# A change to a kernel

A Trainium2 kernel in Tile. Each change is traced through the code before it is run; then its result is given, and at the end why.

## The inputs

From the reference program:

~~~python
D_MODEL = 1024
BATCH = 1
SEQ = 1024
DEPTH = 1
MEM_LEN = 256
MIX_W = 512
N_BRANCH = 3
S5_GROUP_CH = 16
S5_GROUPS = MIX_W // S5_GROUP_CH
S5_STATE = 64
GLA_HEADS = 4
GLA_DK = 64
GLA_DV = 128
GLA_GATE_RANK = 16
GLA_TAU = 16.0
GLA_CHUNK = 64
ATT_GROUPS = ((128, 1), (512, 4), (2048, 16))
ATT_HEADS_PER_GROUP = 4
N_ATT_HEADS = ATT_HEADS_PER_GROUP * len(ATT_GROUPS)
ATT_HEAD_DIM = MIX_W // ATT_HEADS_PER_GROUP
ATT_BLOCK = 128
ALIBI_MAX_EXP = 8.0
X_HEADS = 4
X_HEAD_DIM = D_MODEL // X_HEADS
D_FF = 4 * D_MODEL
RMS_EPS = 1e-6
PROJ_WIDTHS = (MIX_W,
               GLA_HEADS * GLA_DK,
               GLA_HEADS * GLA_DK,
               GLA_HEADS * GLA_DV,
               GLA_GATE_RANK,
               GLA_HEADS * GLA_DV,
               N_ATT_HEADS * ATT_HEAD_DIM,
               N_ATT_HEADS * ATT_HEAD_DIM,
               N_ATT_HEADS * ATT_HEAD_DIM,
               N_BRANCH * D_MODEL)
D_IN = sum(PROJ_WIDTHS)
~~~

The reference program's inputs, by name, type and shape:

~~~text
x: float32 [1, 1024, 1024]
mem: float32 [1, 256, 1024]
g_mix: float32 [1, 1024]
w_in: float32 [1, 1024, 9744]
s5_a_re: float32 [1, 32, 64]
s5_a_im: float32 [1, 32, 64]
s5_log_step: float32 [1, 32]
s5_b_re: float32 [1, 32, 64, 16]
s5_b_im: float32 [1, 32, 64, 16]
s5_c_re: float32 [1, 32, 16, 64]
s5_c_im: float32 [1, 32, 16, 64]
s5_d: float32 [1, 512]
w_glu: float32 [1, 512, 512]
b_glu: float32 [1, 512]
w_gla_gate: float32 [1, 16, 256]
b_gla_gate: float32 [1, 256]
g_gla_out: float32 [1, 128]
w_branch: float32 [1, 3, 512, 1024]
w_out: float32 [1, 1024, 1024]
g_mem: float32 [1024]
g_cross: float32 [1, 1024]
w_xq: float32 [1, 1024, 1024]
w_xkv: float32 [1, 1024, 2048]
w_xo: float32 [1, 1024, 1024]
g_mlp: float32 [1, 1024]
w_up: float32 [1, 1024, 4096]
w_down: float32 [1, 4096, 1024]
g_final: float32 [1024]
~~~

## The kernel

This version passes the check below. Parts that the changes do not touch are left out, as marked.

~~~python
import math
from contextlib import ExitStack
import numpy as np
import concourse.bass as bass
import concourse.tile as tile
from concourse import mybir
F32 = mybir.dt.float32
F32R = mybir.dt.float32r
U8 = mybir.dt.uint8
AF = mybir.ActivationFunctionType
ALU = mybir.AluOpType
AX = mybir.AxisListType
PSUM = bass.MemoryType.PSUM
DRAM = bass.MemoryType.DRAM
P = 128
# ... lines 16 to 26 left out
NCH = SEQ // L5
# ... lines 28 to 40 left out
RATE = {"s5prep": 0.5, "s5a": 1.05, "gprep": 0.7, "gla": 1.0, "s5b": 1.0, "att": 0.75, "merge": 0.75, "tail": 1.5, "loadx": 0.1, "cross": 1.9, "cross2": 2.0, "norm1": 0.8, "norm2": 1.8, "roots": 1.0, "fin": 1.6, "yb": 0.8, "combine": 0.6, "combine2": 1.2, "refill": 1.0}
# ... lines 42 to 49 left out
class Sides:
    def __init__(self):
        self.live = []
    def add(self, gen, rate):
        s = [gen, rate, 0.0]
        self.live.append(s)
        return s
    def tick(self, w=1.0):
        for s in list(self.live):
            s[2] += s[1] * w
            while s[2] >= 1.0 and s in self.live:
                s[2] -= 1.0
                self._step(s)
    def _step(self, s):
        try:
            next(s[0])
        except StopIteration:
            self.live.remove(s)
    def finish(self, s):
        while s in self.live:
            self._step(s)
def body(tc, I, out):
    nc = tc.nc
    PE, V, S, G, SP = nc.tensor, nc.vector, nc.scalar, nc.gpsimd, nc.sync
# ... lines 74 to 92 left out
    def mtile(shape):
        return T(pm, shape, "m")
    def qtile(shape):
        return T(pq, shape, "q")
    def tt(eng, o, a, b, op):
        return eng.tensor_tensor(out=o, in0=a, in1=b, op=op)
    def mul(o, a, b, eng=None):
        return tt(eng or V, o, a, b, ALU.mult)
    def add(o, a, b, eng=None):
        return tt(eng or V, o, a, b, ALU.add)
    def sub(o, a, b, eng=None):
        return tt(eng or V, o, a, b, ALU.subtract)
    def ts(o, a, s1, op0, s2=None, op1=None, eng=None):
        kw = {} if op1 is None else dict(op1=op1)
        return (eng or V).tensor_scalar(out=o, in0=a, scalar1=s1, scalar2=s2, op0=op0, **kw)
    def stt(o, a, s, b, op0, op1):
        return V.scalar_tensor_tensor(out=o, in0=a, scalar=s, in1=b, op0=op0, op1=op1)
    def act(o, a, f, **kw):
        return S.activation(o, a, f, **kw)
    def f(ap):
        return ap.bitcast(F32)
    def split(hi, lo, src):
        S.copy(hi, src)
        sub(lo, src, f(hi))
    def mm(o, l, r, start=True, stop=True, on_top=False):
        PE.matmul(o, l, r, start=start, stop=stop, skip_group_check=on_top)
    npool, close_n = open_pool("n0", side="right")
    xs = []
    def p0_x(t, q):
        x = T(npool, [P, KD, P], "x", bufs=4)
        q.dma_start(x, I["x"][t])
        xs.append(x)
# ... lines 125 to 128 left out
    S.dma_start(ident, I["c_ident"])
# ... lines 130 to 146 left out
    A_hi = T(slot, [P, KD * SEQ], "A_hi", F32R)
    A_lo = T(slot, [P, KD * SEQ], "A_lo", F32R)
    H = [a.rearrange("p (k n) -> p k n", k=KD) for a in (A_hi, A_lo)]
    H2 = [a.rearrange("p (h k n) -> p h k n", h=2, k=KD) for a in (A_hi, A_lo)]
    sides = Sides()
    state = {}
    blocks, gains = [], []
    def plan(src, g=None):
        src = src if isinstance(src, list) else [src]
# ... lines 156 to 163 stand in the diff
    def kp(ap):
        return ap.rearrange("(k p) c -> p k c", p=P)
    w_in = I["w_in"]
    def win(c0, n=256):
        plan(kp(w_in[:, c0:c0 + n]), 0)
    for j in range(2):
        win(C_LR + 264 * j, 264)
    for c in (C_U, C_U + 256, C_GQ, C_GK):
        win(c)
    for i, (n, j) in enumerate(GATES_EARLY):
# ... lines 174 to 204 left out
    for j in range(4 * NC7, NB):
        plan(kp(I["w_down"][256 * j:256 * (j + 1), :]))
    HB = 1056
    class Stream:
        def __init__(self):
            self.i = 0
            self.behind = []
            self.n_load = 0
            self.raw = []
# ... lines 214 to 220 stand in the diff
                    p0_x(1, SP)
                self.load()
            self.begin(0)
        def load(self):
            i, half = divmod(self.n_load, 2)
            self.n_load += 1
            if i >= len(blocks):
                return
            src = blocks[i][half]
            k, c = src[0].shape[1], sum(x.shape[2] for x in src)
            r = T(wp, [P, HB], "raw", bufs=3)
            v = r[:, :k * c].rearrange("p (k c) -> p k c", k=k)
            a = 0
            for x in src:
                SP.dma_start(v[:, :, a:a + x.shape[2]], x)
                a += x.shape[2]
            self.raw.append(r)
        def begin(self, i):
            if i >= len(blocks):
# ... lines 240 to 245 stand in the diff
            src = blocks[i][0]
            k, c = 2 * src[0].shape[1], sum(x.shape[2] for x in src)
            hi = T(wp, [P, 2 * HB], "whi", F32R, bufs=2)
            lo = T(wp, [P, 2 * HB], "wlo", F32R, bufs=2)
            self.hl[i] = (hi, lo, k, c)
            n = k * c
            for q in range(4):
                self.todo.append((hi[:, q * n // 4:(q + 1) * n // 4], lo[:, q * n // 4:(q + 1) * n // 4], q, n // 4, gains[i], k // 4))
        def flush(self):
            while self.behind:
                self.behind.pop(0)()
        def tick(self):
            if self.todo:
                late, self.behind = self.behind, []
                hi, lo, q, n, g, nk = self.todo.pop(0)
                raw = self.raw[0][:, q % 2 * n:q % 2 * n + n]
                if g is None:
                    S.copy(hi, raw)
                    self.behind.append(lambda: sub(lo, raw, f(hi)))
                else:
                    for k in range(nk):
                        c = slice(k * n // nk, (k + 1) * n // nk)
                        gk = gv[:, g, nk * q + k:nk * q + k + 1]
                        act(hi[:, c], raw[:, c], AF.Copy, scale=gk)
                        self.behind.append(lambda c=c, gk=gk: stt(lo[:, c], raw[:, c], gk, f(hi[:, c]), ALU.mult, ALU.subtract))
                        if self.i < 3:
                            self.flush()
                if q % 2:
                    self.raw.pop(0)
                    self.behind.append(self.load)
                for fn in late:
                    fn()
                if self.i < 3 or not self.todo:
                    self.flush()
                return
            if self.n_lo < len(self.queue7):
                self.tick7()
            elif self.queue7 and self.done >= self.n_lo - 4 and self.i < len(blocks) and not isinstance(gains[self.i], tuple) and self.i not in self.hl:
                self.begin(self.i)
# ... lines 285 to 291 stand in the diff
                self.left[i][x] -= 1
                if self.left[i][x] == 0:
                    self.load()
        def tick7(self):
            if self.n_lo < self.n_hi:
                n = self.n_lo
                self.n_lo += 1
# ... lines 299 to 322 stand in the diff
            else:
                if len(self.held) > 3:
                    if self.n_lo <= self.queue7.index(self.held[0]):
                        return
# ... lines 327 to 333 stand in the diff
            elif x == 6:
                sub(out, self.sums[i, 5], self.quarter(i, 0, 0), eng=G)
# ... lines 336 to 355 stand in the diff
            while self.todo:
                self.tick()
            if i not in self.hl:
                self.begin(i)
                while self.todo:
                    self.tick()
            if ahead:
                self.begin(i + 1)
            hi, lo, k, c = self.hl.pop(i)
            return [x[:, :k * c].rearrange("p (k c) -> p k c", k=k) for x in (hi, lo)]
    ws = Stream()
    clock = [0.0, 0]
    TICK = 1280.0
    late = []
    def defer(fn, n=1):
        late.append((clock[1] + n, fn))
    def flush():
        while late:
            late.pop(0)[1]()
    def spend(ns):
        clock[0] += ns
        while clock[0] >= TICK:
            clock[0] -= TICK
            clock[1] += 1
            while late and late[0][0] <= clock[1]:
                late.pop(0)[1]()
            if clock[1] % 2 == 0:
                ws.tick()
            sides.tick()
    def gemm(ps, lhs, rhs, K, first=True, last=True):
        for k in range(K):
# ... lines 387 to 392 left out
            mm(ps, lh, rh, start=(first and k == 0), stop=False)
            mm(ps, lh, rl, start=False, stop=False)
            mm(ps, ll, rh, start=False, stop=(last and k == K - 1))
            if k < K - 1:
                spend(3 * ns)
        clock[0] += 3 * ns
    def both(fn):
        return lambda k: (fn(0, k), fn(1, k))
    def rstd(r, ss, n, width):
        ts(r, ss, 1.0 / n, ALU.mult, EPS, ALU.add, eng=G)
        tt(G, r, r, mhalf[:, :width], ALU.pow)
    SCN = 1.0 / 32
    def root_a(dst, cols):
        ps = qtile([P, 16])[:, :len(cols)]
        for i, a in enumerate(cols):
            for n, c in enumerate(a if isinstance(a, list) else [a]):
                mm(ps[:, i:i + 1], c, ones[:, 0:1], start=(n == 0), stop=(not isinstance(a, list) or n == len(a) - 1))
        ts(dst, ps, EPS, ALU.add)
        tt(G, dst, dst, mhalf[:, :len(cols)], ALU.pow)
    def diag(r, place=None):
        n = r.shape[1]
        dg = (T(ev, [P, 512], "e1", bufs=2) if place is None else T(place, [P, 512], "dg"))[:, :n * P]
# ... lines 415 to 417 left out
    def spread(dg):
        ps = qtile([P, dg.shape[1]])
        mm(ps, ones, dg)
# ... lines 421 to 424 left out
        V.tensor_reduce(out=dst, in_=sq.rearrange("p k n -> p n k"), op=ALU.add, axis=AX.X)
# ... lines 426 to 430 left out
    def cp(o, a):
        alt[0] ^= 1
        if alt[0]:
            S.copy(o, a)
        else:
            V.tensor_copy(o, a)
    def cps(o, a, c):
# ... lines 438 to 440 left out
        else:
            ts(o, a, c, ALU.mult)
# ... lines 443 to 460 left out
    def r_evac(j, t, ps):
        c0, n = (16, 248) if j == 0 else (0, 264)
        d0 = 0 if j == 0 else 248
        if j == 0:
            ts(LR[:, t, :], ps[:, 0:16], RSC[:, t:t + 1], ALU.mult)
        sg = T(ev, [P, 512], "e1", bufs=2)[:, :n]
        act(sg, ps[:, c0:c0 + n], AF.Sigmoid, scale=RSC[:, t:t + 1])
        rg = T(ev, [P, 512], "e2", bufs=2)[:, :n]
        stt(rg, ps[:, c0:c0 + n], RSC[:, t:t + 1], sg, ALU.mult, ALU.mult)
        a = 0
        while a < n:
            b = min(n, a + P - (d0 + a) % P)
            o = (d0 + a) % P
            mul(rg[:, a:b], rg[:, a:b], gob[:, o:o + b - a], eng=G)
            a = b
        SP.dma_start(RG_d[:, t, d0:d0 + n], rg)
    rho = T(cst, [P, 16], "rho")
    def s5a(p, prm):
        N = 16
# ... lines 480 to 497 left out
        ts(n_, th, 1.0 / (2 * math.pi), ALU.mult, MAGIC, ALU.add)
        ts(n_, n_, MAGIC, ALU.subtract)
        stt(a_, n_, -PI2[0], th, ALU.mult, ALU.add)
        stt(a_, n_, -PI2[1], a_, ALU.mult, ALU.add)
        stt(a_, n_, -PI2[2], a_, ALU.mult, ALU.add)
# ... lines 503 to 507 left out
        ts(b_, b_, -1.0, ALU.mult, math.pi / 2, ALU.add)
# ... lines 509 to 524 left out
        sub(ci, x1, x2)
# ... lines 526 to 528 left out
        def cmul(dst, a, b, n):
# ... lines 530 to 533 left out
            t1, t2 = tmp1[:, :, :n], tmp2[:, :, :n]
            mul(t1, PWr[:, :, s1], br)
            mul(t2, PWi[:, :, s1], bi)
            sub(PWr[:, :, d], t1, t2)
            mul(t1, PWr[:, :, s1], bi)
            mul(t2, PWi[:, :, s1], br)
            add(PWi[:, :, d], t1, t2)
# ... lines 541 to 545 left out
        t1 = T(p, [P, N, 16], "wt1")
# ... lines 547 to 549 left out
        mul(t1, Bi, cib)
        sub(Wr, Wr, t1)
        mul(Wi, Bi, crb)
        mul(t1, Br, cib)
        add(Wi, Wi, t1)
# ... lines 555 to 563 left out
        for _ in range(3):
            mul(r2c, rc, rc)
            mul(r2s, rs, rs)
            sub(r2c, r2c, r2s)
            mul(r2s, rc, rs)
            V.tensor_copy(rc, r2c)
            ts(rs, r2s, 2.0, ALU.mult)
        yield
        sd_s5a[1] = RATE["s5a"]
        Kpad = T(p, [32, 4, 240], "Kpad")
        G.memset(Kpad[:, :, 0:112], 0.0)
        for qd in range(4):
# ... lines 576 to 586 left out
            sub(Gr, Gr, gt)
# ... lines 588 to 594 left out
            for g_, nm in ((Gr, "GTr"), (Gi, "GTi")):
                ps = qtile([P, 4, P])
# ... lines 597 to 599 left out
                S.copy(t, ps)
# ... lines 601 to 611 left out
            sub(CLr, CLr, ct)
# ... lines 613 to 617 left out
            stt(fl(CLi), fl(CLi), -1.0, fl(ct), ALU.mult, ALU.subtract)
# ... lines 619 to 622 left out
            ps = qtile([32, 4, P])
            for j in range(4):
                mm(ps[:, j, :], Bdr[:, j0 + j, :], CLr[:, j, 0:8, :].rearrange("p t c -> p (t c)"), stop=False)
                mm(ps[:, j, :], Bdi[:, j0 + j, :], CLi[:, j, 0:8, :].rearrange("p t c -> p (t c)"), start=False)
            yield
            add(Kpad[:, :, 112:128], ps[:, :, 0:16], D0[:, js, :])
            S.copy(Kpad[:, :, 128:240], ps[:, :, 16:128])
# ... lines 630 to 641 left out
            while n < NCH:
# ... lines 643 to 647 left out
                sub(ctab[:, :, d], ctab[:, :, d], x1[:, :, :n])
# ... lines 649 to 660 left out
    def late_loads():
# ... lines 662 to 676 left out
        for i, nm in enumerate(("s5_b_re", "s5_b_im", "s5_c_re", "s5_c_im")):
# ... lines 678 to 680 left out
    wps = mtile([P, 512])
    for i in range(N_WARM):
        mm(wps[:, :P], ones, ones)
    def p1_gemm(t, j, i):
        w = w01[j]
        ps = (mtile if i is None or i % 2 else qtile)([P, 264])
# ... lines 687 to 691 left out
        if i is None or i == len(gemms) - 1:
# ... lines 693 to 696 left out
    ws.tick()
    tile_split(H, xs[0], 0, (1,))
    ws.tick()
    p0_x(2, SP)
    p0_x(3, SP)
    ws.tick()
    ws.tick()
    p0_b(1)
    p0_a(0)
    w01 = [ws.next()]
    next(lload)
    def roots(pieces, got, need, wait=2, place=None):
        for pi, (a, b) in enumerate(pieces):
            while got["in"] < need + pi:
                yield
            for _ in range(wait if need else 0):
                yield
            if need:
                r4 = T(ev, [P, 4], "rs4", bufs=3)[:, :(b - a) // P]
                root_a(r4, [RSB[:, t:t + P] for t in range(a, b, P)])
                yield
            else:
                r4 = RSC[:, a // P:b // P]
            dg = diag(r4, place)
            for _ in range(wait if place is None else 5):
                yield
            ps = spread(dg)
            yield
            S.copy(RSB[:, a:b], ps)
    HALVES = [(0, 512), (512, 1024)]
# ... lines 727 to 731 left out
    def at(i, k, fn, t):
        plan1.setdefault((max(i, 0), k), []).append((fn, t))
    for t in range(NT):
        c = gemms.index((t, 0))
# ... lines 736 to 788 left out
    def s5b(p, GH):
# ... lines 790 to 807 left out
        for qd in range(4):
# ... lines 809 to 842 left out
            c_, s_ = ctab[:, :, 1:NCH], stab[:, :, 1:NCH]
# ... lines 844 to 868 left out
            for q in range(2):
# ... lines 870 to 872 left out
                hi, lo = (g_.rearrange("p (c t) -> p t c", t=L5)[:, 4 * q:4 * q + 4, :] for g_ in gh)
# ... lines 874 to 916 left out
        gla_st.update(eEnd=eEnd, Sts=Sts, Qt=Qt, ready=True)
    def gla(p, B, GQ, GK, GV):
# ... lines 919 to 922 left out
        def tpair(tp, base):
# ... lines 924 to 936 left out
            def e1():
                mul(s["Qe"], s["Qe"], q_)
                act(s["Ke"], s["Ke"], AF.Exp, scale=1.0 / 16)
            def e2():
# ... lines 941 to 998 left out
            def outp(t, o0):
# ... lines 1000 to 1013 left out
                def ob():
# ... lines 1015 to 1020 left out
                    st = r["st"] = T(ev, [P, 8], "gst", bufs=2)
# ... lines 1022 to 1035 left out
                def of():
                    hi = T(ev, [P, 4, P], "e1", F32R, bufs=2)
                    lo = T(ev, [P, 4, P], "e2", F32R, bufs=2)
# ... lines 1039 to 1048 left out
        ev_list.sort(key=lambda e: (e[0], e[1]))
        now = 0
        for tick, _, fn in ev_list:
# ... lines 1052 to 1088 left out
        while any(x in sides.live for x in sd_gla):
# ... lines 1090 to 1109 left out
        act(sg, ps, AF.Sigmoid, bias=bgl[:, fi:fi + 1])
# ... lines 1111 to 1136 left out
        for i, ((n, j, Y, src, dst, before), fi, h) in enumerate(seq):
# ... lines 1138 to 1174 left out
    def att(ip, g, h, q, k, v, O, st):
# ... lines 1176 to 1183 left out
        def stA(h, b):
            first = (b % sub_b) == 0
# ... lines 1186 to 1234 left out
    def merge(ip, O):
# ... lines 1236 to 1239 left out
        for g in range(3):
            d = DIL[g]
            L = T(opool, [16, 2, P], f"L{g}")
            src = ST_d[ip][g].rearrange("(h w b) n -> h w (b n)", h=2, w=2)
# ... lines 1244 to 1254 left out
        N = [16, P]
# ... lines 1256 to 1267 left out
        for g in range(3):
            sub(nn(nm[g], g), nn(mn, g), nv(g, 0))
# ... lines 1270 to 1286 left out
        def wload(u):
            h, c = units[u]
            wbs[u] = []
            for g in range(3):
                w = T(opool, [P, 256], f"wb{g}", bufs=4)
                SP.dma_start(w, W_d[ip][g][h * 8 + 2 * c:h * 8 + 2 * c + 2, :].rearrange("a n -> (a n)").partition_broadcast(P))
                wbs[u].append(w)
# ... lines 1294 to 1297 left out
        for u, (h, c) in enumerate(units):
            if u + 3 < len(units):
                wload(u + 3)
            wb = wbs.pop(u)
            sl = slice(c * 256, (c + 1) * 256)
            ya = T(ev, [P, 2, 256], "e2", bufs=2)
# ... lines 1304 to 1315 left out
    def v_columns(v, d):
        n = 512 // d
        def turn(fi, h, e):
            if d == 4:
                ps = qtile([P, 4, P])
# ... lines 1321 to 1324 left out
            for q in range(2):
                ps = qtile([64, 4, P])
# ... lines 1327 to 1329 left out
        def evac(fi, h, ps):
# ... lines 1331 to 1333 left out
            defer(lambda: turn(fi, h, e), 2)
        fmH(ws.next(), evac)
# ... lines 1336 to 1340 left out
    for ip in range(2):
        Os_prev, Os = Os, []
        for g in range(3):
            d = DIL[g]
            st = T(apool, [P, 2, 2, 8], "st", bufs=2)
            def qk_block(h):
# ... lines 1347 to 1349 left out
                biases.append(bias)
                qk = T(apool, [P, 2, SEQ], "qk", bufs=2)
                def fn(fi, h, ps):
# ... lines 1353 to 1361 left out
                    else:
                        stt(o, i_, QS, rb, ALU.mult, ALU.mult)
                fmH(ws.next(), fn)
                return qk
            qk = qk_block(0)
            if prev is not None:
                sides.finish(prev)
                if g == 0:
                    sd_mg = sides.add(merge(ip - 1, Os_prev), RATE["merge"])
            v = T(apool, [P, NT, 256], "av")
            if g == 0:
                tm(ws.next(), lambda b, ps: cps(v[:, b, :], ps, RSC[:, b:b + 1]), lambda x, k, b: H[x][:, k, b * P:(b + 1) * P])
            else:
                v_columns(v, d)
            if sd_mg is not None and g > 0:
                sides.finish(sd_mg)
            O = T(o0pool if g == 0 else opool, [P, 2, SEQ], f"O{g}", bufs=2 if g == 0 else 1)
            Os.append(O)
            if g == 0:
                O0s.append(O)
            prev = sides.add(att(ip, g, 0, qk[:, 0, :], qk[:, 1, :], v, O, st), RATE["att"])
            qk = qk_block(1)
            sides.finish(prev)
            prev = sides.add(att(ip, g, 1, qk[:, 0, :], qk[:, 1, :], v, O, st), RATE["att"])
    prev[1] = 1.1
    def load_x(X):
        for t in range(NT):
            S.dma_start(X[:, t], I["x"][t])
            yield
    def p4():
        while prev in sides.live:
# ... lines 1393 to 1396 left out
        state["sd_x"] = sides.add(load_x(X), RATE["loadx"])
# ... lines 1398 to 1409 left out
    sd_mg = sides.add(p4(), RATE["tail"])
    for j in (1, 2, 3):
        fmH(ws.next(), gate_evac(2, j))
    while "YC" not in state:
        sides._step(sd_mg)
    YC, X, close_y, close_x = (state[x] for x in ("YC", "X", "close_y", "close_x"))
    def m_src(j):
        def src(fi, h):
# ... lines 1418 to 1420 left out
        return src
    def dst2(j):
        def dst(fi, h, ps, lg, m):
            mul(lg, ps, lg)
            add(m, lg, m, eng=G)
            defer(lambda: split(H2[0][:, h, 4 * j + fi, :], H2[1][:, h, 4 * j + fi, :], m), DEF2)
# ... lines 1427 to 1430 left out
    sides.finish(sd_mg)
    sides.finish(state["sd_x"])
# ... lines 1433 to 1443 left out
    def mem_norm():
# ... lines 1445 to 1456 left out
        S.copy(RSM, spread(dg))
    sd_mem = sides.add(mem_norm(), 0.2)
    def tn(ap):
        return ap.rearrange("p (t n) -> p t n", n=P)
    def residual(a, b, d, ps):
        c = X[:, a // P:b // P, d, :]
        add(c, c, tn(ps))
        if d == 0:
            act(tn(RSB[:, a:b]), c, AF.Square, scale=SCN)
            return
        q = T(ev, [P, 512], "e2", bufs=2)[:, :b - a]
        act(tn(q), c, AF.Square, scale=SCN)
        add(RSB[:, a:b], RSB[:, a:b], q, eng=G)
    def res_gemm(nb, pieces, rhs, last, ready=None):
        for j in range(nb):
            w = ws.next()
            for pi, (a, b) in enumerate(pieces):
                for fi in range(2):
                    if j == 0 and ready is not None:
                        ready(pi, fi)
                    ps = mtile([P, b - a])
                    gemm(ps, both(lambda x, k: w[x][:, k, fi * P:(fi + 1) * P]), both(lambda x, k: rhs(x, k, pi)), KD)
                    residual(a, b, 2 * j + fi, ps)
                last(j - nb + 1, pi)
    def xsplit(got, need):
        for h in range(2):
            for d in range(KD):
                while got["in"] < need(h, d):
                    yield
                c = X[:, 4 * h:4 * h + 4, d, :]
                hi, lo = (tn(x[:, h, d, :]) for x in H2)
                split(hi, lo, c)
# ... lines 1489 to 1491 left out
    sd_n1 = [sides.add(roots(HALVES, got1, 1), RATE["roots"]), sides.add(xsplit(got1, lambda h, d: h + 1), RATE["norm1"])]
# ... lines 1493 to 1495 left out
    res_gemm(4, HALVES, lambda x, k, pi: H2[x][:, pi, k, :], last_w_out)
    sides.finish(sd_mem)
    for j in range(4):
        fm(ws.next(), lambda fi, h, ps: mul(KT[j // 2][:, 2 * (j % 2) + fi, :], ps, RSM), lambda x, k, h: MT[x][:, k, :], nh=1, width=MEM)
    for j in range(4):
        tm(ws.next(), lambda t, ps: cps(VM[t][:, 256 * j:256 * (j + 1)], ps, RCM[:, t:t + 1]),
           lambda x, k, t: MT[x][:, k, t * P:(t + 1) * P], nt=2)
    close_m()
    for x in sd_n1:
        sides.finish(x)
# ... lines 1506 to 1510 left out
    cross = {"done": 0}
    def cross_attention():
# ... lines 1513 to 1522 left out
        def qsplit(u):
# ... lines 1524 to 1527 left out
            hi, lo = t[:, 0], t[:, 1]
            q = QX[p // 2][:, 2 * h:2 * h + 2, p % 2 * 256:(p % 2 + 1) * 256]
            S.copy(hi, q)
            sub(lo, q, f(hi), eng=G)
            qs[u] = (hi, lo)
        def cA(u):
            p, h = units[u]
            qh, ql = qs.pop(u)
            ps = qtile([P, 2, MEM])
            for t in range(2):
                for i in range(2):
                    a = slice(t * P, (t + 1) * P)
                    kh, kl = (x[:, 2 * h + i, :] for x in KS)
                    mm(ps[:, t, :], qh[:, i, a], kh, start=(i == 0), stop=False)
                    mm(ps[:, t, :], qh[:, i, a], kl, start=False, stop=False)
                    mm(ps[:, t, :], ql[:, i, a], kh, start=False, stop=(i == 1))
            sc[u] = ps
        def cS(u):
            ps = sc[u]
            st = T(ev, [P, 4, 2], "cst", bufs=4)
            V.tensor_reduce(out=st[:, 0, :], in_=ps, op=ALU.max, axis=AX.X)
            ts(st[:, 1, :], st[:, 0, :], -SC, ALU.mult)
            sc[u] = ps, st
        def cE(u):
            ps, st = sc.pop(u)
            pr = T(ev, [P, 2, MEM], "e3", bufs=2) if u % 3 == 2 else prs[:, u % 3]
            for t in range(2):
                act(pr[:, t, :], ps[:, t, :], AF.Exp, scale=SC, bias=st[:, 1, t:t + 1], accum_out=st[:, 2, t:t + 1])
            pr_[u] = pr, st
        def cS2(u):
            pr, st = pr_[u]
            V.reciprocal(st[:, 3, :], st[:, 2, :])
            for t in range(2):
                ts(pr[:, t, :], pr[:, t, :], st[:, 3, t:t + 1], ALU.mult)
        def cB(u):
            pr, _ = pr_.pop(u)
            ps = qtile([P, 2, 256])
# ... lines 1565 to 1567 left out
            pt_[u] = [T(ev, [P, 2, 256], nm, F32R, bufs=n) for nm, n in (("e2", 2), ("e1", 2))]
            split(*pt_[u], ps)
        def cC(u):
            p, h = units[u]
            ph, pl = pt_.pop(u)
            po = qtile([P, 2, 256])
            for dd in range(2):
                for i in range(2):
                    vh, vl = (x[:, i, h * 256 + dd * P:h * 256 + (dd + 1) * P] for x in VS)
                    mm(po[:, dd, :], vh, ph[:, i, :], start=(i == 0), stop=False)
                    mm(po[:, dd, :], vh, pl[:, i, :], start=False, stop=False)
                    mm(po[:, dd, :], vl, ph[:, i, :], start=False, stop=(i == 1))
            po_[u] = po
        def cD(u):
            p, h = units[u]
            po = po_.pop(u)
# ... lines 1584 to 1586 left out
            else:
                if h == 0:
                    OX.append(T(cpool, [P, 2, 8, 256], f"qx{p - 2}", F32R))
                o = [OX[p - 2][:, x, k, :] for x in range(2)]
            split(*o, po)
            if h == 3:
                cross["done"] = p + 1
# ... lines 1594 to 1624 left out
    def begin_cross():
        cross["side"] = sides.add(cross_attention(), RATE["cross"])
    for j in range(4):
        fm(ws.next(), lambda fi, h, ps: mul(QX[h][:, 2 * j + fi, :], ps, RSB[:, h * 512:(h + 1) * 512]),
           lambda x, k, h: H2[x][:, h, k, :], mid=begin_cross if j == 3 else None)
    def ready(pi, fi):
        cross["side"][1] = RATE["cross2"]
        while cross["done"] < (2, 3, 4)[pi]:
            sides._step(cross["side"])
    mis, close_mis = open_pool("mis", side="right")
    ws.pool7 = mis
    ng = T(cst, [P, 4], "ng")
    ts(ng, gv[:, 3, 0:4], -1.0, ALU.mult)
    BQ = {i: [a[:, n * 2048:(n + 1) * 2048] for a in (A_hi, A_lo)] for n, i in enumerate((1, 5, 2, 6))}
    def bq(i, k):
# ... lines 1640 to 1646 stand in the diff
        def gk(k):
            return gv[:, 3, k:k + 1]
        def x(h, d):
            return X[:, 4 * h:4 * h + 4, d, :]
        lag = []
        def behind(fn, *key):
            while lag:
                lag.pop(0)()
            if fn:
                lag.append(fn)
            for x in key:
                lag.append(lambda: filled.update({x: True}))
        def gsplit(i, k, src, g, *key):
            hi, lo = (tn(y) for y in bq(i, k))
            act(hi, src, AF.Copy, scale=g)
            behind(lambda: stt(lo, src, g, f(hi), ALU.mult, ALU.subtract), *key)
        def part(i, k, y, eng, *key):
# ... lines 1664 to 1678 stand in the diff
        for k in range(4):
            gsplit(1, k, x(0, k), gk(k))
            y = half1(k)
            yield
            t1.append(msb())
            stt(tn(t1[k]), x(0, k), ng[:, k:k + 1], tn(y), ALU.mult, ALU.add)
# ... lines 1685 to 1690 stand in the diff
        for k in range(4):
            gsplit(2, k, x(0, k + 4), gk(k + 4), *((2,) if k == 3 else ()))
            yield
        for k in range(2):
            t2(k)
            yield
# ... lines 1697 to 1723 stand in the diff
            got2["in"] = 1 + (pi == 2)
            got2["free"] = True
    res_gemm(4, THIRDS, lambda x, k, pi: OX[pi - 1][:, x, k, :] if pi else H2[x][:, 1, k, :], last_xo, ready)
    close_c()
    close_kv()
    fpool, close_f = open_pool("ffn")
    for n, i in enumerate((7, 4, 3)):
        BQ[i] = [T(fpool, [P, 2048], f"b{n}{x}", F32R) for x in range(2)]
    got2["end"] = True
    ACT_d = T(dr, [NC7, 7, 4, P, 512], "ACT_d")
    ACR_d = T(dr, [NB - 4 * NC7, 2, 2, P, 512], "ACR_d")
    fills, loads, pend = [], [], []
    def refill():
# ... lines 1737 to 1743 stand in the diff
        while len(loads) < 5 and len(loads) < len(fills):
            r = T(mis, [P, 512], "dg") if filled["r"] % 5 == 4 else msb()
            filled["r"] += 1
            SP.dma_start(r, fills[len(loads)][2])
            loads.append(r)
        if not fills or fills[0][0] > ws.done:
            return moved
        _, key, _, (hi, lo) = fills.pop(0)
        r = loads.pop(0)
        S.copy(hi, r)
        pend.append((hi, lo, r, key, filled["n"]))
        filled["n"] += 1
        return True
    def refilling():
        while True:
            refill()
# ... lines 1760 to 1800 stand in the diff
            SP.dma_start(ACT_d[c, i - 1, n], src)
        def put2(fi, h, src):
            if whole:
                SP.dma_start(ACR_d[n, fi, h], src)
# ... lines 1805 to 1873 stand in the diff
        def to(h, d, eng=None):
            x = X[:, 4 * h:4 * h + 4, d, :]
            return lambda t: add(x, x, tn(t), eng=eng)
        def got_6(b):
            if c == 0:
                U[m] = msb(("e1", "e2")[m // 2])
                S.copy(U[m], b)
            else:
                add(U[m], U[m], b)
        def got_1(a):
# ... lines 1884 to 1891 stand in the diff
        eng.dma_start(out[t][:, k, :], X[:, t, k, :])
    def fin(a, b, ss, quick):
        n = (b - a) // P
        for _ in range(0 if quick else 3):
            yield
        r4 = T(ev, [P, 4], "rs4", bufs=3)[:, :n]
        root_a(r4, [[x[:, t:t + P] for x in ss] for t in range(0, b - a, P)])
        for _ in range(2):
            yield
        dg = diag(r4)
        yield
        ps = spread(dg)
        yield
        if quick:
            S.copy(RSB[:, b - P:b], ps[:, b - a - P:])
        for t in range(n):
            for q in range(0, KD, 4):
# ... lines 1909 to 1912 left out
                store(a // P + t, q, 4, (SP, S)[q // 4] if quick else SP)
                yield
    def down(js, pieces, final):
        ac, w = [acts.pop(j) for j in js], [ws.next()]
        for a, b in pieces:
            group = 4 if len(js) > 1 and a == 0 else 1
            for d0 in range(0, KD, group):
                pss = [qtile([P, b - a]) for _ in range(group)]
                for i in range(len(js)):
                    for x in range(group):
                        d = d0 + x
                        gemm(pss[x], both(lambda x, k: w[i][x][:, k, d * P:(d + 1) * P]),
                             both(lambda x, k: ac[i][x][:, k, a:b]), 2, i == 0, i == len(js) - 1)
                        if i < len(w) < len(js):
                            w.append(ws.next(ahead=False))
                for x in range(group):
                    final(a, b, d0 + x, pss[x])
    def to_x(a, b, d, ps):
        c = X[:, a // P:b // P, d, :]
        add(c, c, tn(ps))
    def to_out(a, b, d, ps):
        c = X[:, a // P:b // P, d, :]
        add(c, c, tn(ps))
        q = RSB[:, a:b] if d == 0 else T(ev, [P, 512], "e3", bufs=2)[:, :b - a]
        act(tn(q), c, AF.Square, scale=SCN)
        if 0 < d < KD - 1:
            add(RSB[:, a:b], RSB[:, a:b], q, eng=G)
        act(c, c, AF.Copy, scale=gv[:, 4, d:d + 1])
        if d == KD - 2 and b == SEQ:
            for x in list(sides.live):
                sides.finish(x)
        if d == KD - 1:
            g = fin(a, b, [RSB[:, a:b], q], b == SEQ)
            if b < SEQ:
                sides.add(g, RATE["fin"])
                return
# ... lines 1949 to 1955 stand in the diff
                for k in range(4):
                    fills.append((n0 + p_ + 1, (c, i), ACT_d[c, i - 1, k], bq(i, k)))
            return
        for n in range(NB - 4 * NC7):
            acts[4 * NC7 + n] = a = [x.rearrange("p (f n) -> p f n", f=2) for x in BQ[ORD[n]]]
            for fi in range(2):
                for h in range(2):
                    fills.append((n0 + n + 1, ("tail", n), ACR_d[n, fi, h], [x[:, fi, h * 512:(h + 1) * 512] for x in a]))
    sd_f = None
    for j in range(NB):
        if j == NB - 1:
            flush()
            refills(j, False)
            sd_f = sides.add(refilling(), RATE["refill"])
# ... lines 1970 to 1976 left out
    for j in range(4 * NC7, NB - 2):
        need(("tail", j - 4 * NC7))
        down([j], HALVES, to_x)
    for j in range(NB - 2, NB):
        need(("tail", j - 4 * NC7))
    sides.live.remove(sd_f)
# ... lines 1983 to 1987 left out
def _consts():
    i = np.arange(P)
    lm = np.zeros((P, 7, 64), np.float32)
    for li, h in enumerate(LEVELS):
# ... lines 1992 to 2011 left out
def _layout(inp):
# ... lines 2013 to 2027 left out
    sq.update(_consts())
# ... lines 2029 to 2042 left out
~~~

## The check

Each version is built for the chip and then run in the instruction-level simulator with its race detector on. The run must end, and the outputs must be finite and agree with the reference within bounds. A version can fail by a data race, a semaphore race, a deadlock, NaN or inf, wrong values, a read of memory that it has not written, or a refusal by the build. The simulator fills memory that was never written with NaN and refuses most reads of bytes that still belong to an earlier tile. Tile gives a tile its slot at its first write; tiles of one tag take their slots in the order in which the code first writes them, while other ready work may be reordered; a deadlock over slots is found when the kernel is built.

## Change 1, to the kernel above

~~~diff
--- before.py
+++ after.py
@@ -156,8 +156,9 @@
         k = src[0].shape[1] // 2
         blocks.append([[x[:, i * k:(i + 1) * k, :] for x in src] for i in range(2)])
         gains.append(g)
-    ORD0, ORD = (1, 5, 2, 3, 6, 7, 4), (6, 1, 7, 5, 2, 4, 3)
-    SUMS = {ORD0: ((5, 0), (6, 1), (3, 1), (7, 3)), ORD: ((5, -2), (6, -1), (7, 1), (3, 5))}
+    ORD0, ORD = (1, 2, 8, 4), (6, 1, 7, 5, 2, 4, 3)
+    SUMS = {ORD0: (), ORD: ((5, -2), (6, -1), (7, 1), (3, 5))}
+    QUARTER = {1: (0, 0), 2: (1, 0), 4: (1, 1), 8: (0, 1)}
     def plan7(a, b):
         blocks.append([[a], [b]])
         gains.append(ORD0 if ORD0 not in gains else ORD)
@@ -214,7 +215,7 @@
             self.hl = {}
             self.todo = []
             self.sums, self.n_hi, self.n_lo, self.done, self.started = {}, 0, 0, 0, False
-            self.queue7, self.sum_queue, self.parts, self.pair = [], [], {}, None
+            self.queue7, self.sum_queue, self.parts, self.pair, self.starts = [], [], {}, None, set()
             self.rows, self.left, self.held, self.n_sum = {}, {}, [], 0
             for x in range(3):
                 if x == 2:
@@ -240,6 +241,7 @@
                 return
             if isinstance(gains[i], tuple):
                 n0, q = len(self.queue7), gains[i]
+                self.starts.add(n0)
                 self.queue7 += [(i, x) for x in q]
                 self.sum_queue += [(i, x, n0 + due) for x, due in SUMS[q]]
                 return
@@ -285,7 +287,7 @@
         def quarter(self, i, half, m):
             if i not in self.rows:
                 self.rows[i] = [self.raw.pop(0), self.raw.pop(0)]
-                self.left[i] = [4, 4]
+                self.left[i] = [4, 4] if gains[i] == ORD else [2, 2]
             return self.rows[i][half][:, :4 * 256].rearrange("p (k c) -> p k c", k=4)[:, :, m * P:(m + 1) * P]
         def used(self, i, *halves):
             for x in halves:
@@ -299,24 +301,24 @@
                 hi, lo, src = self.parts[n]
                 sub(lo, src, f(hi))
                 i, x = self.queue7[n]
-                if x in (1, 2, 4):
-                    self.used(i, 0 if x == 1 else 1)
+                if x in QUARTER:
+                    self.used(i, QUARTER[x][0])
             n = self.n_hi
             free = n // 4 == 0 or (self.started and self.done >= 4 * (n // 4 - 1))
             if n < len(self.queue7) and free:
                 i, x = self.queue7[n]
-                if x in (1, 2, 4) or (i, x) in self.sums:
+                if x in QUARTER or (i, x) in self.sums:
                     if n % 4 == 0:
                         self.pair = [T(wp, [P, 2 * HB], nm, F32R, bufs=2) for nm in ("whi", "wlo")]
                     hi, lo = (y[:, n % 4 * 512:(n % 4 + 1) * 512].rearrange("p (k c) -> p k c", k=4) for y in self.pair)
-                    src = self.sums[i, x] if (i, x) in self.sums else self.quarter(i, x > 1, x == 4)
+                    src = self.sums[i, x] if (i, x) in self.sums else self.quarter(i, *QUARTER[x])
                     S.copy(hi, src)
                     self.parts[n] = (hi, lo, src)
                     self.n_hi += 1
             if not self.sum_queue or self.sum_queue[0][2] > self.n_hi:
                 return
             i, x, _ = self.sum_queue[0]
-            if x == 3 and self.queue7.index((i, 6)) < self.queue7.index((i, 3)):
+            if x == 3:
                 if self.n_lo <= self.queue7.index((i, 6)):
                     return
                 out = self.sums[i, 6]
@@ -327,7 +329,7 @@
                     self.held.pop(0)
                 out = T(*(ev, [P, 512], "e3") if self.n_sum % 2 else (self.pool7, [P, 512], "s7"), bufs=2).rearrange("p (k c) -> p k c", k=4)
                 self.n_sum += 1
-                self.held.append((i, max((6, 3), key=lambda y: self.queue7.index((i, y))) if x == 6 else x))
+                self.held.append((i, 3 if x == 6 else x))
             self.sum_queue.pop(0)
             if x == 5:
                 add(out, self.quarter(i, 0, 1), self.quarter(i, 1, 1), eng=G)
@@ -336,20 +338,26 @@
             elif x == 7:
                 sub(out, self.quarter(i, 0, 0), self.quarter(i, 0, 1), eng=G)
             else:
-                sub(out, self.quarter(i, 1, 0), self.sums[i, 6], eng=G)
+                sub(out, self.quarter(i, 1, 0), out, eng=G)
             self.sums[i, x] = out
             self.used(i, *{5: (0, 1), 6: (0,), 7: (0,), 3: (1,)}[x])
-        def product(self):
+        def part(self, n):
             self.started = True
-            if self.done % 7 == 0:
+            if n in self.starts:
+                self.starts.discard(n)
                 self.i += 1
                 if self.i < len(blocks) and isinstance(gains[self.i], tuple):
                     self.begin(self.i)
-            while self.n_lo <= self.done:
+            while self.n_lo <= n:
                 before = (self.n_lo, self.n_hi, len(self.sum_queue))
                 self.tick7()
                 assert before != (self.n_lo, self.n_hi, len(self.sum_queue)), before
-            return self.parts.pop(self.done)[:2]
+            return self.parts[n][:2]
+        def end(self):
+            self.parts.pop(self.done)
+            self.done += 1
+            if self.todo:
+                self.tick()
         def next(self, ahead=True):
             i = self.i
             self.i += 1
@@ -1640,7 +1648,7 @@
         return [x[:, k * 512:(k + 1) * 512] for x in BQ[i]]
     def msb(tag="fm"):
         return T(mis, [P, 512], "fm", bufs=4) if tag == "fm" else T(ev, [P, 512], tag, bufs=2)
-    got2 = {"in": 0, "j": 0, "free": False, "end": False}
+    got2 = {"in": 0, "j": 0, "free": False, "end": False, "first": False}
     sd_n2 = []
     filled = {"n": 0, "r": 0}
     def combine():
@@ -1664,15 +1672,13 @@
             hi, lo = bq(i, k)
             S.copy(hi, y)
             behind(lambda: sub(lo, y, f(hi), eng=eng), *key)
-        def half1(k, tag="e1"):
-            y = msb(tag)
+        def half1(k):
+            y = msb("e1")
             act(tn(y), x(1, k), AF.Copy, scale=gk(k))
             return y
         def t2(k, *key):
-            z = msb("e2")
-            stt(tn(z), x(1, k + 4), gk(k + 4), tn(t1[k]), ALU.mult, ALU.subtract)
-            stt(tn(t1[k]), x(0, k + 4), gk(k + 4), tn(z), ALU.mult, ALU.subtract)
-            part(6, k, z, V, *key)
+            stt(tn(t1[k]), x(1, k + 4), gk(k + 4), tn(t1[k]), ALU.mult, ALU.subtract)
+            part(6, k, t1[k], V, *key)
         while got2["j"] < 2:
             yield
         t1 = []
@@ -1685,6 +1691,7 @@
             part(5, k, t1[k], V)
             yield
         behind(None)
+        filled[1] = filled[5] = True
         while not got2["free"]:
             yield
         sd_c[1] = RATE["combine2"]
@@ -1697,27 +1704,34 @@
         while not got2["end"]:
             yield
         for k in range(4):
+            gsplit(4, k, x(1, k), gk(k), *(("B12",) if k == 3 else ()))
+            yield
+        for k in range(4):
             gsplit(3, k, x(1, k + 4), gk(k + 4), *((3,) if k == 3 else ()))
             yield
         for k in range(2, 4):
             t2(k, *((6,) if k == 3 else ()))
             if k == 3:
-                y = half1(0, "e2")
+                y = half1(0)
             yield
         for k in range(4):
             stt(tn(y), x(1, k + 4), gk(k + 4), tn(y), ALU.mult, ALU.subtract)
             part(7, k, y, V, *((7,) if k == 3 else ()))
             if k < 3:
-                y = half1(k + 1, "e2")
+                y = half1(k + 1)
+            yield
+        behind(None)
+        while not got2["first"]:
             yield
         for k in range(4):
+            stt(tn(t1[k]), x(0, k + 4), gk(k + 4), tn(t1[k]), ALU.mult, ALU.subtract)
             part(4, k, t1[k], V, *((4,) if k == 3 else ()))
             yield
         behind(None)
     sd_c = sides.add(combine(), RATE["combine"])
     def last_xo(j, pi):
         if j == -1 and pi == 2:
-            sd_n2.append(sides.add(roots(HALVES, got2, 1, 2, mis), RATE["roots"]))
+            sd_n2.extend(sides.add(roots(HALVES[h:h + 1], got2, h + 1, 2, mis), RATE["roots"]) for h in range(2))
         if pi == 2:
             got2["j"] = j + 4
         if j == 0:
@@ -1737,7 +1751,7 @@
         moved = False
         if pend:
             hi, lo, r, key, n = pend.pop()
-            sub(lo, r, f(hi), eng=G if n % 3 == 2 else V)
+            sub(lo, r, f(hi), eng=G if n % 5 == 4 else V)
             if not fills or fills[0][1] != key:
                 filled[key] = True
             moved = True
@@ -1760,41 +1774,34 @@
             yield
     def need(key):
         while not filled.get(key):
-            if key in (2, 3, 4, 6, 7) and sd_c in sides.live:
+            if not isinstance(key, tuple):
                 sides._step(sd_c)
             else:
                 assert refill(), key
-    def seven(key, on, order):
-        def prod(i, ps, first):
-            need(key(i))
-            hi, lo = ws.product()
-            for k in range(4):
-                bh, bl = bq(i, k)
-                mm(ps, hi[:, k, :], bh, start=(first and k == 0), stop=False, on_top=not first)
-                mm(ps, hi[:, k, :], bl, start=False, stop=False, on_top=not first)
-                mm(ps, lo[:, k, :], bh, start=False, stop=(k == 3), on_top=not first)
-                if k < 3:
-                    spend(3 * 512 / 2.4)
-            clock[0] += 3 * 512 / 2.4
-            ws.done += 1
-            if ws.todo:
-                ws.tick()
+    def group(i, key, n, ps, first, last=True):
+        need(key)
+        hi, lo = ws.part(n)
+        for k in range(4):
+            bh, bl = bq(i, k)
+            mm(ps, hi[:, k, :], bh, start=(first and k == 0), stop=False, on_top=not first)
+            mm(ps, hi[:, k, :], bl, start=False, stop=False, on_top=not first)
+            mm(ps, lo[:, k, :], bh, start=False, stop=(k == 3), on_top=not first)
+            if k < 3:
+                spend(3 * 512 / 2.4)
+        clock[0] += 3 * 512 / 2.4
+        if last:
+            ws.end()
+    def seven(key, on):
         a, b = mtile([P, 512]), mtile([P, 512])
         c, d = qtile([P, 512]), qtile([P, 512])
-        first = order == ORD0
-        for i, ps in zip(order, (a, d, a, d, b, c, c) if first else (b, a, c, d, a, c, d)):
-            if first and i == 4:
-                ps = mtile([P, 512])
-            prod(i, ps, i not in (2, 3) and (first or i != 4))
+        for i, ps in zip(ORD, (b, a, c, d, a, c, d)):
+            group(i, key(i), ws.done, ps, i not in (2, 3, 4))
             if i in on:
                 on[i](ps)
-    filled[1] = filled[5] = True
-    j7 = gains.index(ORD0)
     R0, R1 = RSB[:, 0:512], RSB[:, 512:1024]
     def up(j):
         c, n = divmod(j, 4)
         whole = c == NC7
-        st = {}
         def put(i, src):
             if whole:
                 return
@@ -1805,69 +1812,57 @@
         def relu2(o, src, rb):
             stt(o, src, 0.0, rb, ALU.max, ALU.mult)
             act(o, o, AF.Square)
-        first = j == 0
-        u, v, r, w = {}, {}, {}, {}
-        def got_12(ps):
-            u[0], v[0] = msb("e1"), msb("e1")
-            S.copy(u[0], ps)
-        def got_5(ps):
-            S.copy(v[0], ps)
-        def got_u(ps):
-            add(u[0], u[0], ps)
-        def got_v(c_, d):
-            add(v[0], c_, d)
-            if first:
-                for x in sd_n2:
-                    sides.finish(x)
-            relu2(v[0], v[0], R1)
-            put(3, v[0])
-            put2(1, 1, v[0])
-        def got_11(a):
-            r[0] = msb("e2")
-            relu2(r[0], a, R0)
-            put(1, r[0])
-            put2(0, 0, r[0])
-        def got_21(c_):
-            if not first:
-                w[0] = msb("e2")
-            add(w[0], w[0] if first else u[0], c_)
-            relu2(w[0], w[0], R0)
-            put(2, w[0])
-            put2(1, 0, w[0])
-        def got_7(c_):
-            if first:
-                w[0] = msb("e2")
-                add(w[0], u[0], c_)
-                got_v(w[0], v[0])
-                got_11(st["a"])
-                got_22(st["d"])
-            else:
-                add(v[0], u[0], c_)
-        def got_4(c_):
-            got_21(c_)
-            defer(sums)
-        def got_22(d):
-            add(u[0], u[0], d)
-            relu2(u[0], u[0], R1)
-            put2(0, 1, u[0])
-            if not whole and not first:
-                defer(sums)
+        t = {}
+        def result(i, h, rows, src, tag, put_i):
+            if i not in t:
+                t[i] = msb(tag)
+            relu2(t[i], t[i] if src is None else src, (R0, R1)[h])
+            if put_i:
+                put(put_i, t[i])
+            put2(rows, h, t[i])
         def sums():
             t1, t2, t4 = msb(), msb(), msb()
-            sub(t1, u[0], r[0], eng=G)
-            sub(t2, v[0], t1, eng=G)
-            sub(u[0], v[0], u[0], eng=G)
-            sub(t4, w[0], t2, eng=G)
-            for i, t in ((5, t1), (6, t2), (7, u[0]), (4, t4)):
-                put(i, t)
-        def keep(n):
-            return lambda ps: st.update({n: ps})
-        on = {7: got_7}
-        if first:
-            on.update({1: got_12, 5: got_5, 2: keep("a"), 3: keep("d"), 6: got_u, 4: got_4})
-        else:
-            on.update({4: got_21, 3: got_22, 6: got_12, 1: got_u, 5: lambda d: got_v(v[0], d), 2: got_11})
-        seven(lambda i: i, on, gains[j7 + j])
+            u, v, r, w = (t[i] for i in "uvrw")
+            sub(t1, u, r, eng=G)
+            sub(t2, v, t1, eng=G)
+            sub(u, v, u, eng=G)
+            sub(t4, w, t2, eng=G)
+            for i, y in ((5, t1), (6, t2), (7, u), (4, t4)):
+                put(i, y)
+        if j == 0:
+            for h in range(2):
+                for x in sd_n2[:h + 1]:
+                    if h:
+                        sides.finish(x)
+                for q in range(2):
+                    ps = (mtile, qtile)[q]([P, 512])
+                    for n, i in enumerate(((1, 2), (4, 3))[h]):
+                        group(i, "B12" if (h, i) == (1, 4) else i, 2 * q + n, ps, n == 0, h == 1)
+                    if not h and not q:
+                        sides.finish(sd_n2[0])
+                    if h and not q:
+                        need(7)
+                    result("rwuv"[2 * h + q], h, q, ps, "e1" if h else "e2", ((1, 2), (None, 3))[h][q])
+            got2["first"] = True
+            defer(sums)
+            return
+        def got_6(ps):
+            t["u"], t["v"] = msb("e1"), msb("e1")
+            S.copy(t["u"], ps)
+        def got_5(d):
+            add(t["v"], t["v"], d)
+            result("v", 1, 1, None, None, 3)
+        def got_4(c_):
+            t["w"] = msb("e2")
+            add(t["w"], c_, t["u"])
+            result("w", 0, 1, None, None, 2)
+        def got_3(d):
+            add(t["u"], t["u"], d)
+            result("u", 1, 0, None, None, None)
+            if not whole:
+                defer(sums)
+        seven(lambda i: i, {6: got_6, 1: lambda a: add(t["u"], t["u"], a), 7: lambda c_: add(t["v"], t["u"], c_), 5: got_5,
+                            2: lambda a: result("r", 0, 0, a, "e2", 1), 4: got_4, 3: got_3})
     U = {}
     def down7(c, m):
         d0, d1 = 2 * m, 2 * m + 1
@@ -1884,8 +1879,8 @@
             add(U[m], U[m], a)
             if c == NC7 - 1:
                 for h, d in ((1, d0), (0, d1), (1, d1)):
-                    to(h, d, G)(U[m])
-        seven(lambda i: (c, i), {6: got_6, 1: got_1, 7: to(1, d1), 5: to(1, d1), 2: to(0, d0), 4: to(0, d1), 3: to(1, d0)}, ORD)
+                    to(h, d)(U[m])
+        seven(lambda i: (c, i), {6: got_6, 1: got_1, 7: to(1, d1), 5: to(1, d1), 2: to(0, d0), 4: to(0, d1), 3: to(1, d0)})
     acts = {}
     def store(t, q, n, eng):
         k = slice(q, q + n)
@@ -1949,7 +1944,7 @@
             for _ in g:
                 pass
     def refills(block, tail):
-        n0 = 7 * block
+        n0 = 7 * block - 3
         c = (block - NB + 1) // 4
         if not tail:
             for p_, i in enumerate(ORD):
~~~

### Trace

1. Hunks, in the diff's order.
 - `ORD0` becomes `(1, 2, 8, 4)`, `SUMS[ORD0]` becomes empty, and `QUARTER` maps ids to (K half, feature half).
 - Stream: a `starts` set; `left` is `[2, 2]` for the first block; `tick7` uses `QUARTER`; sum 3 always takes `sums[i, 6]`; `product` splits into `part(n)` and `end()`. Touches tags raw, whi, wlo, s7, e3.
 - `combine`: `got2["first"]`; `half1` uses e1 only; `t2` works in place in t1 (tag fm, 4 bufs); BQ[4] first holds B12, later operand 4; `filled[1]` and `filled[5]` are set inside.
 - Two `roots` generators, one per half of RSB. `refill` sends 1 of 5 subs to G.
 - `group`, `seven` and `up` are rewritten, with a direct 2x2 product for j == 0; the final adds of `down7` go to V; `refills` uses `n0 = 7 * block - 3`.

2. Stream indices. `queue7` holds numbers 0..3 for block 0, with quarters (0,0), (1,0), (0,1), (1,1). Half 0 is used by ids 1 and 8 and half 1 by ids 2 and 4, so `[2, 2]` runs to zero exactly once each. `starts` gets 0, then 4, then 11. `part(0)` discards 0, raises `self.i` and begins the next block. On the second pass (h = 1) `part(0)` is no longer in `starts`, so nothing advances twice. `parts` is kept for h = 0 (`last` is `h == 1`, False) and popped by `end()` in the order 0, 1, 2, 3. The pair slots: number 8 needs `done >= 4`, so the pair for 0..3 is finished before the third pair is asked for.

3. Can `quarter` for sum 5 of the next block pop an empty `raw`? Its due is 4 - 2 = 2, but it enters `sum_queue` only at `part(0)`. The previous block's gemms spend 2 x 1024 columns x 8 x 3 / 2.4, about 20 us, or 16 clocks and 8 ws ticks. Four hi/lo parts take about five ticks, so both raws are normally released and reloaded by then. That closes with the printed loop, apart from the unseen lines of the `THIRDS` loop.

4. Operand algebra. `t1` = B12 - B11. `t2` gives B22 - t1, operand 6, in place. The last loop gives B21 - operand 6, operand 4 as before. The deferred `sub(lo, y, f(hi))` of part 6 is drained by a later `behind` before t1 is overwritten. Key 7 is drained by the new `behind(None)` ahead of `while not got2["first"]`, so `need(7)` ends. "B12" is drained by the first `gsplit(3, ...)`. `need(4)` first comes in up(1), after `got2["first"] = True`. No endless stepping.

5. Slots of tag fm: `sums` of up(0) wants three fm tiles while the four t1 tiles are live. Their last uses (stt, S.copy, sub) depend on X and on matmuls that read B12, and not on `sums`. By these dependences alone there is no cycle.

6. Norm scales. `roots(HALVES[h:h + 1], got2, h + 1, ...)` waits for `in` of 1 or 2, both reached. `sides.finish(sd_n2[0])` stands before the first use of R0; for h = 1 both are finished before R1. Closed.

7. PSUM of `seven`: b, a, c, d, a, c, d for 6, 1, 7, 5, 2, 4, 3. `i not in (2, 3, 4)` starts groups 6, 1, 7, 5; 2 lands on a, 4 on c, 3 on d, the same as the removed condition for ORD. In the direct branch each `ps` has one start (n == 0, k == 0) and one follower with `start=False`. The Trainium skill's PSUM page says a matmul without `first_mm` adds where the bit is set, which holds here because the first matmul wrote all 512 columns.

8. Results of the direct branch: "rwuv"[2h + q] with `put_i` 1, 2, None, 3. r, w, u, v match ids and halves of the removed `got_*`. Where do these puts land? The body of `put` is `SP.dma_start(ACT_d[c, i - 1, n], src)`. `i` is its parameter; `c` and `n` are free names, taken from `c, n = divmod(j, 4)` in `up`. For j = 0 that gives c = 0, n = 0.

9. The new branch stands directly in `up`: `for n, i in enumerate(((1, 2), (4, 3))[h]):`. This rebinds `up`'s own `n`, the cell that `put` reads. Trip h = 0, q = 0: n runs 0 then 1, the groups get numbers 0 and 1, and the loop leaves n = 1. Then `result("r", 0, 0, ps, "e2", 1)` calls `put(1, ...)`, which stores to ACT_d[0, 0, 1], not ACT_d[0, 0, 0]. Trip q = 1: n ends at 1 again, so w goes to ACT_d[0, 1, 1]. h = 1, q = 1: v goes to ACT_d[0, 2, 1].

10. `defer(sums)` runs later, still with n = 1: its puts 5, 6, 7 and 4 go to ACT_d[0, 4..6, 1] and ACT_d[0, 3, 1]. Is n set back? Nothing follows before `return`, and each call of `up` has its own cell. up(1) has n = 1 and stores to the same seven places; Tile orders these writes, so block 0's activations are simply overwritten. up(2) and up(3) store to 2 and 3; up(4) has c = 1.

11. Does anything else write ACT_d[0, *, 0]? The one printed write is in `put`, and c = 0 with n = 0 arises only from j = 0. Who reads it? `refills` appends `ACT_d[c, i - 1, k]` for k in range(4), so k = 0 is loaded by `SP.dma_start(r, fills[len(loads)][2])` into an fm or dg tile, then S.copy makes hi from it for down7(0, ...). `ACT_d` is a single fresh DRAM tile, `T(dr, [NC7, 7, 4, P, 512], "ACT_d")`, so those bytes were never written. The call that reaches `refills` for c = 0 is the printed `refills(j, False)`, and `down7`'s `if c == 0` shows the chunk is used.

12. Remaining places. `n0 = 7 * block - 3` equals 4 + 7(block - 1), right. `put2` for j = 0 is a no-op, since `whole` is false. V adding U[m] into X is legal SBUF work.

13. Weighing. The shadowed `n` holds on every schedule: the seven slices ACT_d[0, 0..6, 0] are never stored and are then loaded. The load of unwritten DRAM comes first; it would then read the simulator's NaN fill. A report as NaN is the near alternative. The forecast is failure by a read of memory never written.

Verdict before the run: it reads memory that it has not written, or goes out of bounds (chance of passing: 4 in 100).

### Result

The version produced NaN or inf.

~~~text
NonfiniteError: ACT_d_2130_14244 has 65536 nan elements, 100%
~~~

## Trying a fix

Steps 9 to 11 found this fault: the loop in up rebinds the n that put reads. The message's 65536 NaN elements, 100%, are 128 x 512, one slice of ACT_d such as ACT_d[0, 0, 0], never stored for j == 0. The loop needs a name of its own.

~~~diff
--- before.py
+++ after.py
@@ -1837,6 +1837,6 @@
                 for q in range(2):
                     ps = (mtile, qtile)[q]([P, 512])
-                    for n, i in enumerate(((1, 2), (4, 3))[h]):
-                        group(i, "B12" if (h, i) == (1, 4) else i, 2 * q + n, ps, n == 0, h == 1)
+                    for s, i in enumerate(((1, 2), (4, 3))[h]):
+                        group(i, "B12" if (h, i) == (1, 4) else i, 2 * q + s, ps, s == 0, h == 1)
                     if not h and not q:
                         sides.finish(sd_n2[0])
~~~

With s as the loop name, n stays 0 for j == 0, so the three direct puts and the four of sums fill all seven slices ACT_d[0, 0..6, 0]. Group numbers and start flags are unchanged, and no tile or instruction is added. The remaining risk is a value error or race in the new direct product, the in-place t2 or down7 that the NaN hid; the recounted algebra speaks against it. Chance of passing: 89 in 100.

The patched version passed the check.

The pass confirms that the rename cures the fault: `n` keeps its value from `divmod`, and the stores for `j == 0` reach the slices that `refills` later queues. It adds no order and gives up no part of the change. The other hunks passed only together, so none is proven alone, and the patched version was not run on a chip. The printed code shows no second place to mend.

## Why change 1 failed

The deciding rule is Python's: a closure looks its variable up when it is called, and so sees the value bound at that time. `put` takes `i` and `src` as parameters but reads `c` and `n` from `up`. Before the change `up` bound `n` only in `c, n = divmod(j, 4)`, and the products ran inside `seven`, whose loop names are its own. A chip would be harmed too (not run): stale DRAM would enter `down7`, and block 0's activations are lost.

The trace in hindsight. The cause was forecast rightly; only the label of the report was not. Step 9 decided it, by seeing that the loop "rebinds `up`'s own `n`, the cell that `put` reads"; steps 10 and 11 counted the seven slices.

Step 13 is right that "The load of unwritten DRAM comes first". It missed in its forecast of "failure by a read of memory never written": the report was the NaN that it named as the near alternative. The error names `ACT_d` itself, so the NaN was met there.

Step 3 leaned on unseen lines of the `THIRDS` loop. The patched version, alike but for the rename, passed, which settles the doubts on `raw`, the fm slots and the norm scales for the simulator.

To carry over. When a change puts a loop straight into a function whose nested helpers read its local names, check each new loop variable against the names those helpers read, deferred calls included.
